# A change to a kernel

A Trainium2 kernel in Tile for eight cores. Each change is traced through the code before it is run; then its result is given, and at the end why.

## The inputs

From the reference program:

~~~python
D_MODEL = 1024
BATCH = 1
SEQ = 512
DEPTH = 1
N_HEADS = 16
N_KV_HEADS = 2
GROUP = N_HEADS // N_KV_HEADS
HEAD_DIM = 64
WINDOW = 128
BLOCK = 128
ATTN_SCALE = 1.0 / math.sqrt(HEAD_DIM)
NEG_INF = -1e30
POOL_WINDOWS = (2, 4, 8, 16)
N_POOL_GROUPS = len(POOL_WINDOWS)
POOL_GROUP = 128
POOL_W = N_POOL_GROUPS * POOL_GROUP
Q_W = N_HEADS * HEAD_DIM
KV_W = N_KV_HEADS * HEAD_DIM
IN_W = Q_W + 2 * KV_W + POOL_W + 2 * D_MODEL
SPLITS = (Q_W, Q_W + KV_W, Q_W + 2 * KV_W, Q_W + 2 * KV_W + POOL_W, Q_W + 2 * KV_W + POOL_W + D_MODEL)
PEER_HEADS = 8
N_KEYS = 128
N_EXPERTS = N_KEYS * N_KEYS
D_KEY = 256
D_HALF = D_KEY // 2
PEER_TOPK = 16
PEER_CHUNK = 128
EPS = 1e-5
kernel_name = 'hybrid_swa_pool_peer_block'
_drawn_inputs = setup_float32
def setup_float32(seed: int = 0) -> dict:
    key = jax.random.key(0)
    ks = jax.random.split(key, 16)
    f32 = jnp.float32
    L = DEPTH
    nrm = lambda k, shape, std: jax.random.normal(k, shape, f32) * std
    return {
        'x': jax.random.normal(ks[0], (BATCH, SEQ, D_MODEL), f32),
        'ln_mix_g': 1.0 + nrm(ks[1], (L, D_MODEL), 0.05),
        'w_in': nrm(ks[2], (L, D_MODEL, IN_W), D_MODEL ** -0.5),
        'b_in': nrm(ks[3], (L, IN_W), 0.02),
        'attn_sinks': nrm(ks[4], (L, N_HEADS), 0.5),
        'w_attn_up': nrm(ks[5], (L, Q_W, D_MODEL), Q_W ** -0.5),
        'w_pool_grp': nrm(ks[6], (L, N_POOL_GROUPS, POOL_GROUP, POOL_GROUP), POOL_GROUP ** -0.5),
        'pool_scale': 1.0 + nrm(ks[7], (L, POOL_W), 0.1),
        'w_pool_up': nrm(ks[8], (L, POOL_W, D_MODEL), POOL_W ** -0.5),
        'w_o': nrm(ks[9], (L, D_MODEL, D_MODEL), D_MODEL ** -0.5),
        'ln_ffn_g': 1.0 + nrm(ks[10], (L, D_MODEL), 0.05),
        'w_query': nrm(ks[11], (L, D_MODEL, PEER_HEADS * D_KEY), D_MODEL ** -0.5),
        'sub_keys': nrm(ks[12], (L, PEER_HEADS, 2, N_KEYS, D_HALF), D_HALF ** -0.5),
        'u_experts': nrm(ks[13], (L, N_EXPERTS, D_MODEL), D_MODEL ** -0.5),
        'v_experts': nrm(ks[14], (L, N_EXPERTS, D_MODEL), PEER_HEADS ** -0.5),
        'ln_final_g': 1.0 + nrm(ks[15], (D_MODEL,), 0.05),
    }
def setup_float32(seed=0):
    import zlib
    import numpy as np
    out = dict(_drawn_inputs(seed))
    spreads = {}
    factors = {'b_in': 2.749, 'attn_sinks': 8.0}
    for name, (base, spread) in spreads.items():
        noise = np.random.default_rng([zlib.crc32(name.encode()), seed]).standard_normal(out[name].shape)
        drawn = base * np.exp(spread * noise) if base else spread * noise
        out[name] = __import__('jax').numpy.asarray(drawn.astype(out[name].dtype))
    for name, factor in factors.items():
        out[name] = (out[name] * factor).astype(out[name].dtype)
    return out
def setup_inputs():
    return {k: jnp.asarray(v).astype(jnp.bfloat16) for k, v in setup_float32(0).items()}
~~~

## The kernel

This version passes the check below. Parts that the changes do not touch are left out, as marked.

~~~python
import math
import concourse.bass as bass
from concourse import mybir
BF = mybir.dt.bfloat16
F32 = mybir.dt.float32
I32 = mybir.dt.int32
OP = mybir.AluOpType
AF = mybir.ActivationFunctionType
AX = mybir.AxisListType
G8 = [list(range(8))]
MESH = ("core_a", "core_b", "hbm")
NEG = -1.0e30
def input_shard_spec():
    return {
        "w_query": (None, None, MESH),
        "sub_keys": (None, MESH, None, None, None),
        "u_experts": (None, MESH, None),
        "v_experts": (None, MESH, None),
    }
def kernel(tc, ins, outs):
    nc = tc.nc
    out = outs[0]
    V, A, P, T, S = nc.vector, nc.scalar, nc.gpsimd, nc.tensor, nc.sync
# ... lines 24 to 34 left out
    SYNC = mybir.DependencyInfo(mybir.DependencyClass.Sync, mybir.DependencyReason.DATA)
    def a2a(dst, src, pattern, stream, **kw):
        with tc.collective(replica_groups=G8, shared_outs=[dst], sems=1, stream=stream) as cc:
            (recv,) = cc.sems
            inc = cc.remote_dma_broadcast_einops(dst, src, remote_sem=recv, **{kw.pop("kind", "rearrange"): pattern}, **kw)
            cc.wait_inc(recv, inc, acquire=[dst])
    pid_s = S.partition_id()
    pid_v = V.partition_id()
    with tc.sbuf_pool(name="c", bufs=1) as C:
        hT = C.tile([128, 8, 64], F32, name="hT")
        hN = C.tile([64, 4, 2, 128], F32, name="hN")
        hR = C.tile([128, 2, 64, 4], F32, name="hR")
        gfin = C.tile([64, 256], F32, name="gfin")
        uT = C.tile([128, 16, 8, 128], BF, name="uT")
        skT = C.tile([128, 2, 128], BF, name="skT")
        xall = C.tile([128, 8, 8, 64], BF, name="xall")
        F_cm = tc.sbuf_pool(name="f", bufs=1)
        F = F_cm.__enter__()
        xt = F.tile([128, 4, 1024], BF, name="xt")
        for t in range(4):
            S.dma_start(out=xt[:, t, :], in_=x[t * 128:(t + 1) * 128, :])
        NR = 52
        rA = F.tile([NR, 128], BF, name="rA")
        A.dma_start(out=rA[0:8, :], in_=ins["ln_mix_g"][0].rearrange("(k p) -> k p", p=128))
        wz = F.tile([128, 8, 640], BF, name="wz")
# ... lines 60 to 69 left out
        brow = F.tile([1, 144], BF, name="brow")
        gf4 = F.tile([4, 256], BF, name="gf4")
# ... lines 72 to 79 left out
        S.dma_start(out=brow[0:1, 0:128], in_=b_in[0:1, bass.ds(grp * 128 + 1280, 128)])
        wg = F.tile([128, 128], BF, name="wg")
        S.dma_start(out=wg[:], in_=w_grp[bass.ds(grp, 1), :, :].rearrange("o p n -> (o p) n"))
        wpu = F.tile([128, 4, 1024], BF, name="wpu")
        S.dma_start(out=wpu[:], in_=w_pup.rearrange("(k p) n -> p k n", p=128))
        wau = F.tile([128, 8, 1024], BF, name="wau")
# ... lines 86 to 88 left out
        S.dma_start(out=gf4[:], in_=ins["ln_final_g"].rearrange("(q f) -> q f", f=256))
        xo = F.tile([64, 1024], BF, name="xo")
        S.dma_start(out=xo[:], in_=x[bass.ds(pid_s * 64, 64), :])
        wo = F.tile([128, 8, 1024], BF, name="wo")
        wo3 = w_o.rearrange("(k p) n -> p k n", p=128)
        held1, held2 = [], []
# ... lines 95 to 98 left out
        wq = C.tile([128, 8, 256], BF, name="wq")
        held1.append(S.dma_start(out=wq[:], in_=w_q.rearrange("(k p) n -> p k n", p=128)))
        sk = F.tile([128, 2, 128], BF, name="sk")
        held1.append(S.dma_start(out=sk[:], in_=sub_keys[0].rearrange("s k d -> k s d")))
        u3 = u_e.rearrange("(i p) d -> p i d", p=128)
        uns = []
        for b in range(8):
            un = F.tile([128, 2, 1024], BF, name="un", bufs=6)
            ld = S.dma_start(out=un[:], in_=u3[:, 2 * b:2 * b + 2, :])
            (held1 if b < 2 else held2).append(ld)
            uns.append(un)
        EN = mybir.EngineType
        with tc.psum_pool(name="pf", bufs=1) as PF, tc.manual_schedule(engines={EN.PE, EN.DVE, EN.Activation}):
            def zt(dtype=F32):
                return PF.tile([128, 512], F32, name="z", tag="z", bufs=4)
            def tt_(shape):
                return PF.tile(shape, BF, name="t", tag="t", bufs=2)
            def smt(shape, dt=F32):
                return PF.tile(shape, dt, name="sm", tag="sm", bufs=1)
            ones_bf = C.tile([128, 128], BF, name="ones_bf")
            P.memset(ones_bf[:], 1.0)
            wide = F.tile([128, 512], BF, name="wide")
            P.memset(wide[:], 0.0)
            id_bf = C.tile([128, 128], BF, name="id_bf")
            P.affine_select(id_bf[:], ones_bf[:], [[-1, 128]], OP.is_equal, 0.0, base=0, channel_multiplier=1)
            nhalf = C.tile([128, 1], F32, name="nhalf")
            P.memset(nhalf[:], -0.5)
            def warm(n):
                wps = smt([128, 512])
                for _ in range(n):
                    T.matmul(wps[:], ones_bf[:], wide[:], start=True, stop=True)
            xnT = F.tile([128, 8, 512], BF, name="xnT")
            gmix = F.tile([128, 8], BF, name="gmix")
            xns, rss = {}, {}
            warm(8)
            def sq(t):
                junk = F.tile([128, 1024], BF, name="junk", bufs=2)
                ss = F.tile([128, 1], F32, name="ss", bufs=4)
                A.activation(junk[:], xt[:, t, :], AF.Square, accum_out=ss[:])
                ms = F.tile([128, 1], F32, name="ms", bufs=4)
                P.tensor_scalar(ms[:], ss[:], 1.0 / 1024, 1e-5, OP.mult, OP.add)
                rss[t] = F.tile([128, 1], F32, name="rs", bufs=4)
                P.tensor_tensor(rss[t][:], ms[:], nhalf[:], OP.pow)
            def xn_(t):
                xns[t] = F.tile([128, 1024], BF, name="xn", bufs=3)
                V.tensor_scalar(xns[t][:], xt[:, t, :], rss[t][:], None, OP.mult)
            def xT_(t):
                tp = tt_([128, 8, 128])
                for k in range(8):
                    T.transpose(tp[:, k, :], xns[t][:, k * 128:(k + 1) * 128], id_bf[:])
                xns[t] = tp
            def ev(t):
                V.tensor_tensor(xnT[:, :, t * 128:(t + 1) * 128], xns[t][:], gmix[:].unsqueeze(2).to_broadcast([128, 8, 128]), OP.mult)
            gp_ = smt([128, 8], BF)
            T.transpose(gp_[:], rA[0:8, :], id_bf[0:8, 0:8])
            V.tensor_copy(gmix[:], gp_[:])
            with tc.high_priority():
                for t in range(4):
                    sq(t)
            xn_(0)
            xT_(0)
            xn_(1)
# ... lines 161 to 163 left out
            xn_(2)
            ev(1)
            warm(2)
            xT_(2)
            xn_(3)
            ev(2)
            warm(2)
            xT_(3)
            ev(3)
            warm(2)
            gcols = F.tile([128, NR], BF, name="gcols")
            cB = F.tile([128, 5], F32, name="cB")
            sink = F.tile([128, 2], F32, name="sink")
            sink16 = F.tile([128, 16], F32, name="sink16")
            gffn = gcols[:, 8:16]
            pscf = cB[:, 4:5]
            gq_ = smt([128, NR], BF)
            T.transpose(gq_[:], rA[:], id_bf[0:NR, 0:NR])
            V.tensor_copy(gcols[:], gq_[:])
            sps = smt([128, 16])
            T.matmul(sps[:], ones_bf[0:1, :], brow[0:1, 128:144], start=True, stop=True)
            V.tensor_copy(sink16[:], sps[:])
            V.tensor_copy(cB[:, 0:1], gcols[:, bass.ds(pid_v + 16, 1)])
            V.tensor_copy(cB[:, 1:2], gcols[:, bass.ds(pid_v // 4 + 50, 1)])
            V.tensor_copy(cB[:, 2:4], gcols[:, bass.ds(pid_v * 2 + 30, 2)])
            V.tensor_copy(cB[:, 4:5], gcols[:, bass.ds(pid_v // 2 + 46, 1)])
            V.tensor_copy(sink[:], sink16[:, bass.ds(pid_v * 2, 2)])
            bh = F.tile([128, 4], F32, name="bh")
            V.tensor_scalar(bh[:], cB[:, 0:4], 0.5, None, OP.mult)
            kT = F.tile([128, 640], BF, name="kT")
            P.memset(kT[:, 0:128], 0.0)
            vk = F.tile([128, 5, 64], BF, name="vk")
            P.memset(vk[:, 0, :], 0.0)
            mask = F.tile([128, 256], BF, name="mask")
# ... lines 198 to 200 left out
            mask0 = F.tile([128, 256], BF, name="mask0")
            P.tensor_copy(mask0[:, 128:256], mask[:, 128:256])
            P.memset(mask0[:, 0:128], NEG)
            pm = F.tile([128, 4, 2, 128], BF, name="pm")
            w4 = F.tile([128, 4], F32, name="w4")
# ... lines 206 to 210 left out
            tio = F.tile([128, 128], F32, name="tio")
            P.iota(tio[:], [[1, 128]], base=1, channel_multiplier=0, allow_small_or_imprecise_dtypes=True)
            ones_f = C.tile([128, 128], F32, name="ones_f")
            P.memset(ones_f[:], 1.0)
            id_f = C.tile([128, 128], F32, name="id_f")
            P.affine_select(id_f[:], ones_f[:], [[-1, 128]], OP.is_equal, 0.0, base=0, channel_multiplier=1)
            io7 = C.tile([128, 256], I32, name="io7")
            P.iota(io7[:], [[0, 2], [1, 128]], base=0, channel_multiplier=0)
            iob = C.tile([128, 128, 16], BF, name="iob")
            P.iota(iob[:], [[1, 128], [0, 16]], base=0, channel_multiplier=0, allow_small_or_imprecise_dtypes=True)
            bones = C.tile([64, 16, 4], F32, name="bones")
# ... lines 222 to 224 left out
            rep = C.tile([4, 16, 4], BF, name="rep")
            P.affine_select(rep[:], ones_bf[0:4, 0:64].rearrange("p (a b) -> p a b", b=4), [[0, 16], [-1, 4]], OP.is_equal, 0.0, base=0, channel_multiplier=1)
            def zmm(o):
                ps = zt()
                for k in range(8):
                    T.matmul(ps[:], wz[:, k, o:o + 128], xnT[:, k, :], start=(k == 0), stop=(k == 7))
                return ps
            zkv = zmm(128)
            A.activation(kT[0:64, 128:640], zkv[0:64, :], AF.Identity, bias=cB[0:64, 1:2])
            V.tensor_scalar(kT[64:128, 128:640], zkv[0:64, :], cB[0:64, 1:2], None, OP.add)
            vT = F.tile([128, 512], BF, name="vT")
            V.tensor_scalar(vT[64:128, :], zkv[64:128, :], cB[64:128, 1:2], None, OP.add)
            zq = zmm(0)
            qT = F.tile([128, 512], BF, name="qT")
            A.activation(qT[:], zq[:], AF.Identity, bias=cB[:, 0:1])
            vps = tt_([128, 4, 64])
            for b in range(4):
                T.transpose(vps[:, b, :], vT[64:128, b * 128:(b + 1) * 128], id_bf[64:128, 64:128])
            V.tensor_copy(vk[:, 1:5, :], vps[:])
            ops = PF.tile([128, 512], F32, name="ops", tag="o", bufs=1)
            so = F.tile([128, 8, 64], BF, name="so")
            U = {}
            def a_sc(u):
                bp, h = divmod(u, 2)
                hsl = slice(64 * h, 64 * h + 64)
                sp = zt()
                spv = sp[:].rearrange("p (b k) -> p b k", b=2)
                for c in range(2):
                    b = 2 * bp + c
                    T.matmul(spv[:, c, :], id_bf[:], (mask if b else mask0)[:], start=True, stop=False)
                    T.matmul(spv[:, c, :], qT[hsl, b * 128:(b + 1) * 128], kT[hsl, b * 128:b * 128 + 256], start=False, stop=True)
                mx = F.tile([128, 2], F32, name="mx", bufs=2)
                V.tensor_reduce(mx[:], spv, AX.X, OP.max)
                mm = F.tile([128, 2], F32, name="mm", bufs=2)
                V.tensor_scalar(mm[:], mx[:], 0.125, sink[:, h:h + 1], OP.mult, OP.max)
                nm = F.tile([128, 2], F32, name="nm", bufs=2)
                V.tensor_scalar(nm[:], mm[:], -1.0, None, OP.mult)
                U[u] = (spv, nm)
            def a_exp(u):
                h = u % 2
                spv, nm = U[u]
                es = F.tile([128, 2], F32, name="es", bufs=2)
                pr = F.tile([128, 2, 256], BF, name="pr", bufs=2)
                sm = F.tile([128, 2], F32, name="sm", bufs=2)
                for c in range(2):
                    A.activation(pr[:, c, :], spv[:, c, :], AF.Exp, bias=nm[:, c:c + 1], scale=0.125, accum_out=sm[:, c:c + 1])
                A.activation(es[:], nm[:], AF.Exp, bias=sink[:, h:h + 1])
                U[u] = (es, pr, sm)
            def a_nrm(u):
                es, pr, sm = U[u]
                V.tensor_tensor(sm[:], sm[:], es[:], OP.add)
                rc = F.tile([128, 2], F32, name="rc", bufs=2)
                V.reciprocal(rc[:], sm[:])
                for c in range(2):
                    V.tensor_scalar(pr[:, c, :], pr[:, c, :], rc[:, c:c + 1], None, OP.mult)
            def a_T(u):
                es, pr, sm = U[u]
                pt = tt_([128, 2, 2, 128])
                for c in range(2):
                    for kb in range(2):
                        T.transpose(pt[:, c, kb, :], pr[:, c, kb * 128:(kb + 1) * 128], id_bf[:])
                pT = F.tile([128, 2, 2, 128], BF, name="pT", bufs=2)
                V.tensor_copy(pT[:], pt[:])
                U[u] = pT
            def a_pv(u):
                bp, h = divmod(u, 2)
                hsl = slice(64 * h, 64 * h + 64)
                pT = U[u]
                for c in range(2):
                    b = 2 * bp + c
                    for kb in range(2):
                        T.matmul(ops[hsl, b * 128:(b + 1) * 128], vk[:, b + kb, :], pT[:, c, kb, :], start=(kb == 0), stop=(kb == 1))
            s1 = F.tile([128, 8, 3, 64], BF, name="s1")
            pms = F.tile([128, 3, 128], BF, name="pms")
            invs = F.tile([128, 512], F32, name="invs")
            def pool_consts():
                gv = pid_v // 2
                wcol = F.tile([128, 1], F32, name="wcol")
                V.tensor_copy(wcol[:], w4[:, bass.ds(gv, 1)])
                V.tensor_copy(pms[:, 0:2, :], pm[:, bass.ds(gv, 1), :, :].rearrange("p o a b -> p (o a) b"))
                cnt = F.tile([128, 128], F32, name="cnt")
                V.tensor_scalar(cnt[:], tio[:], wcol[:], None, OP.min)
                dg = F.tile([128, 128], BF, name="dg")
                V.tensor_tensor(dg[:], cnt[:], id_bf[:], OP.mult)
                dg2 = F.tile([128, 128], BF, name="dg2")
                V.tensor_scalar(dg2[:], id_bf[:], wcol[:], None, OP.mult)
                V.reciprocal(invs[:, 0:16], cnt[:, 0:16])
                V.tensor_tensor(pms[:, 2, :], pms[:, 1, :], dg[:], OP.subtract)
                V.tensor_copy(invs[:, 16:512], invs[:, 15:16].to_broadcast([128, 496]))
                V.tensor_tensor(pms[:, 1, :], pms[:, 1, :], dg2[:], OP.subtract)
            pzs = F.tile([128, 4, 128], BF, name="pzs")
            def p_z():
                pz = zt()
                for t in range(4):
                    for k in range(8):
                        T.matmul(pz[:, t * 128:(t + 1) * 128], xnT[:, k, t * 128:(t + 1) * 128], wz[:, k, 256:384], start=(k == 0), stop=False)
                    T.matmul(pz[:, t * 128:(t + 1) * 128], ones_bf[0:1, :], brow[0:1, 0:128], start=False, stop=True)
                A.copy(pzs[:].rearrange("p a b -> p (a b)"), pz[:])
            plT = F.tile([128, 512], BF, name="plT")
            def p_band():
                pp = zt()
                for t in range(4):
                    if t:
                        T.matmul(pp[:, t * 128:(t + 1) * 128], pzs[:, t - 1, :], pms[:, 0, :], start=True, stop=False)
                        T.matmul(pp[:, t * 128:(t + 1) * 128], pzs[:, t, :], pms[:, 1, :], start=False, stop=True)
                    else:
                        T.matmul(pp[:, 0:128], pzs[:, 0, :], pms[:, 2, :], start=True, stop=True)
                V.tensor_tensor(plT[:], pp[:], invs[:], OP.mult)
            def p_grp():
                yg = zt()
                T.matmul(yg[:], wg[:], plT[:], start=True, stop=True)
                A.activation(s1[:, :, 0, :], yg[:].rearrange("p (s t) -> p s t", s=8), AF.Copy, scale=pscf)
            def gate(g):
                zg = zmm(384 + 128 * g)
                A.activation(s1[:, :, 1 + g, :], zg[:].rearrange("p (s t) -> p s t", s=8), AF.Tanh, bias=bh[:, 2 + g:3 + g], scale=0.5)
            a_sc(0)
            a_sc(1)
            a_exp(0)
            a_exp(1)
            p_z()
            pool_consts()
            a_nrm(0)
            a_sc(2)
            a_exp(2)
            a_T(0)
            a_nrm(1)
            gate(0)
            a_pv(0)
            a_T(1)
            a_sc(3)
            a_exp(3)
# ... lines 356 to 359 left out
            p_grp()
            gate(1)
            a_pv(2)
            a_nrm(3)
            a_T(3)
            a_pv(3)
            last = V.tensor_copy(so[:].rearrange("p s t -> p (s t)"), ops[:])
            for ld in held1:
                tc.add_manual_dep(ld.ins, last.ins.name, SYNC, reason="loads behind the exchange")
            r1 = F.tile([128, 8, 192], BF, name="r1")
            a2a(r1[:], s1[:].rearrange("p s a t -> p s (a t)"), "R p S f -> S p R f", "f")
            ro = F.tile([128, 8, 64], BF, name="ro")
            a2a(ro[:], so[:], "R p S f -> S p R f", "f")
            xop = tt_([128, 8, 64])
            for k in range(8):
                T.transpose(xop[:, k, :], xo[:, k * 128:(k + 1) * 128], id_bf[0:64, 0:64])
            xoT = F.tile([128, 8, 64], F32, name="xoT")
            A.copy(xoT[:], xop[:])
            u_done = [0]
            def u_tr(n):
                for _ in range(n):
                    i = u_done[0]
                    u_done[0] += 1
                    up = PF.tile([128, 8, 128], BF, name="up", tag="t", bufs=2)
                    for k in range(8):
                        T.transpose(up[:, k, :], uns[i // 2][:, i % 2, k * 128:(k + 1) * 128], id_bf[:])
                    if i % 2:
                        A.copy(uT[:, i, :, :], up[:])
                    else:
                        V.tensor_copy(uT[:, i, :, :], up[:])
# ... lines 390 to 394 left out
            mB = F.tile([128, 8, 64], BF, name="mB")
            V.scalar_tensor_tensor(mB[:].rearrange("p (c a) t -> p c a t", a=2), r1v[:, 4:8, 1:3, :], 1.0, yp[:].rearrange("p (c a t) -> p c a t", c=4, a=2), OP.add, OP.mult)
            ya = zt()
            for ct in range(8):
                for c in range(8):
                    T.matmul(ya[:, ct * 64:(ct + 1) * 64], wau[:, c, ct * 128:(ct + 1) * 128], ro[:, c, :], start=(c == 0), stop=(c == 7))
            mA = F.tile([128, 8, 64], BF, name="mA")
            V.scalar_tensor_tensor(mA[:].rearrange("p (c a) t -> p c a t", a=2), r1v[:, 0:4, 1:3, :], 1.0, ya[:].rearrange("p (c a t) -> p c a t", c=4, a=2), OP.add, OP.mult)
            mg = F.tile([128, 8, 64], BF, name="mg")
            V.tensor_tensor(mg[:], mA[:], mB[:], OP.add)
            hs = F.tile([128, 8, 64], BF, name="hs")
            hg = F.tile([128, 8, 64], F32, name="hg")
            for hf in range(2):
                hp_ = zt()
                for c4 in range(4):
                    ct = 4 * hf + c4
                    for c in range(8):
                        T.matmul(hp_[:, c4 * 64:(c4 + 1) * 64], wo[:, c, ct * 128:(ct + 1) * 128], mg[:, c, :], start=(c == 0), stop=(c == 7))
                sl = slice(4 * hf, 4 * hf + 4)
                V.scalar_tensor_tensor(hT[:, sl], hp_[:, 0:256].rearrange("p (c t) -> p c t", c=4), 0.5, xoT[:, sl], OP.mult, OP.add)
                A.activation(hs[:, sl], hT[:, sl], AF.Square)
                V.tensor_tensor(hg[:, sl], hT[:, sl], gffn[:, sl].unsqueeze(2).to_broadcast([128, 4, 64]), OP.mult)
            nps = smt([64, 1])
            for k in range(8):
                T.matmul(nps[:], hs[:, k, :], ones_bf[:, 0:1], start=(k == 0), stop=(k == 7))
            hms = F.tile([64, 1], F32, name="hms")
            V.tensor_scalar(hms[:], nps[:], 1.0 / 1024, 1e-5, OP.mult, OP.add)
            hrs = F.tile([64, 1], F32, name="hrs")
            P.tensor_tensor(hrs[:], hms[:], nhalf[0:64, :], OP.pow)
            dgr = F.tile([64, 64], F32, name="dgr")
            V.tensor_scalar(dgr[:], id_f[0:64, 0:64], hrs[:], None, OP.mult)
            u_tr(1)
            rb = zt()
            T.matmul(rb[:, 0:64], ones_f[0:64, :], dgr[:], start=True, stop=True)
            x2 = F.tile([128, 8, 64], BF, name="x2")
            last = V.tensor_tensor(x2[:], hg[:], rb[:, 0:64].unsqueeze(1).to_broadcast([128, 8, 64]), OP.mult)
            a2a(xall[:].rearrange("p r k t -> p r (k t)"), x2[:].rearrange("p k t -> p (k t)"), "R p f -> S p R f", "f", kind="repeat")
            for ld in held2:
                tc.add_manual_dep(ld.ins, last.ins.name, SYNC, reason="loads behind the exchange")
# ... lines 434 to 439 left out
            A.copy(gfin[:], gps[0:64, 0:256])
            A.copy(hR[:], hT[:].rearrange("p (q a) t -> p a t q", a=2))
            u_tr(15)
        F_cm.__exit__(None, None, None)
        with tc.psum_pool(name="pb", bufs=1, reuse_waits="tile") as PB, tc.sbuf_pool(name="b", bufs=1, reuse_waits="tile") as B:
            v3 = v_e.rearrange("(i p) d -> p i d", p=128)
            vns = []
            for b in range(4):
                vn = B.tile([128, 4, 1024], BF, name="vn%d" % b)
                S.dma_start(out=vn[:], in_=v3[:, 4 * b:4 * b + 4, :])
                vns.append(vn)
            def at():
                return PB.tile([128, 512], F32, name="a", tag="a", bufs=4)
            def st(shape, dt=F32):
                return PB.tile(shape, dt, name="s", tag="s", bufs=2)
            qh = B.tile([128, 2, 4, 8, 16], BF, name="qh")
            def q_half(s):
                qp = at()
                for k in range(8):
                    T.matmul(qp[:], wq[:, k, s * 128:(s + 1) * 128], xall[:, :, k, :], start=(k == 0), stop=(k == 7))
                o_, i_ = qh[:, s].rearrange("p m r t -> p r m t"), qp[:].rearrange("p (r m t) -> p r m t", r=8, m=4)
                if s == 0:
                    V.tensor_copy(o_, i_)
                else:
                    A.copy(o_, i_)
            gl = B.tile([128, 16, 512], BF, name="gl")
            glv = gl[:].rearrange("p i (r m t) -> p i r m t", r=8, m=4)
            def u_tile(i):
                ap = at()
                for k in range(8):
                    T.matmul(ap[:], uT[:, i, k, :], xall[:, :, k, :], start=(k == 0), stop=(k == 7))
                A.activation(gl[:, i, :], ap[:], AF.Gelu)
            def scores(m):
                ps = st([128, 2, 128])
                for s in range(2):
                    T.matmul(ps[:, s, :], qh[:, s, m].rearrange("p r t -> p (r t)"), skT[:, s, :], start=True, stop=True)
                return ps
            def topk(m, ps):
                pk = B.tile([128, 2, 128], I32, name="pk", bufs=2)
                V.scalar_tensor_tensor(pk[:], ps[:].bitcast(I32), -128, io7[:].rearrange("p (s k) -> p s k", s=2), OP.bitwise_and, OP.bitwise_or)
                pkf = pk[:].bitcast(F32)
                top = B.tile([128, 2, 16], F32, name="top", bufs=2)
                tmp = B.tile([128, 2, 128], F32, name="tmp", bufs=2)
                for s in range(2):
                    V.max(top[:, s, 0:8], pkf[:, s, :])
                for s in range(2):
                    V.match_replace(tmp[:, s, :], top[:, s, 0:8], pkf[:, s, :], -3.0e38)
                for s in range(2):
                    V.max(top[:, s, 8:16], tmp[:, s, :])
                ti = top[:].bitcast(I32)
                ij = B.tile([128, 2, 16], I32, name="ij", bufs=2)
                V.tensor_scalar(ij[:, 0, :], ti[:, 0, :], 127, 7, OP.bitwise_and, OP.logical_shift_left)
                V.tensor_scalar(ij[:, 1, :], ti[:, 1, :], 127, None, OP.bitwise_and)
                cs = B.tile([128, 100], F32, name="cs", bufs=2)
                ci = B.tile([128, 100], I32, name="ci", bufs=2)
                for (dst, src, op) in ((cs, top, OP.add), (ci, ij, OP.bitwise_or)):
                    for (o, a0, na, nb) in ((0, 0, 4, 16), (64, 4, 12, 3)):
                        V.tensor_tensor(dst[:, o:o + na * nb].rearrange("p (a b) -> p a b", a=na),
                                        src[:, 0, a0:a0 + na].unsqueeze(2).to_broadcast([128, na, nb]),
                                        src[:, 1, 0:nb].unsqueeze(1).to_broadcast([128, na, nb]), op)
                cp = B.tile([128, 100], I32, name="cp", bufs=2)
                V.scalar_tensor_tensor(cp[:], cs[:].bitcast(I32), -16384, ci[:], OP.bitwise_and, OP.bitwise_or)
                cpf = cp[:].bitcast(F32)
                fin = B.tile([128, 16], F32, name="fin", bufs=2)
                tmp2 = B.tile([128, 100], F32, name="tmp2", bufs=2)
                V.max(fin[:, 0:8], cpf)
                nm = B.tile([128, 1], F32, name="nm2", bufs=2)
                V.match_replace(tmp2[:], fin[:, 0:8], cpf, -3.0e38)
                V.tensor_scalar(nm[:], fin[:, 0:1], -0.5, None, OP.mult)
                V.max(fin[:, 8:16], tmp2[:])
                th = B.tile([128, 16], F32, name="th", bufs=2)
                A.activation(th[:], fin[:], AF.Tanh, bias=nm[:], scale=0.5)
                fi = fin[:].bitcast(I32)
                se = B.tile([128, 2, 16], I32, name="se", bufs=2)
                V.tensor_scalar(se[:, 0, :], fi, 7, 127, OP.logical_shift_right, OP.bitwise_and)
                V.tensor_scalar(se[:, 1, :], fi, 127, None, OP.bitwise_and)
                sel = B.tile([128, 3, 16], BF, name="sel", bufs=2)
                V.tensor_copy(sel[:, 0:2, :], se[:])
                dn = B.tile([128, 16], F32, name="dn", bufs=2)
                V.tensor_scalar(dn[:], th[:], -1.0, 1.0, OP.mult, OP.add)
                V.reciprocal(dn[:], dn[:])
                ee = B.tile([128, 16], F32, name="ee", bufs=2)
                es = B.tile([128, 1], F32, name="es2", bufs=2)
                V.scalar_tensor_tensor(ee[:], th[:], 1.0, dn[:], OP.add, OP.mult, accum_out=es[:])
                V.reciprocal(es[:], es[:])
                V.tensor_scalar(sel[:, 2, :], ee[:], es[:], None, OP.mult)
                sr = B.tile([16, 3, 8, 16], BF, name="sr", bufs=2)
                a2a(sr[:], sel[:], "R (S t) a k -> S t a R k", "sel")
                return sr
            def g_onehots(m, sr):
                sp = st([128, 3, 16], BF)
                for a in range(3):
                    T.transpose(sp[:, a, :], sr[:, a].rearrange("p r k -> p (r k)"), id_bf[0:16, 0:16])
                sc = B.tile([128, 3, 16], BF, name="sc", bufs=2)
                V.tensor_copy(sc[:], sp[:])
                oi = B.tile([128, 128, 16], BF, name="oi", bufs=2)
                wj = B.tile([128, 128, 16], BF, name="wj", bufs=2)
                def row(a):
                    return sc[:, a, :].unsqueeze(1).to_broadcast([128, 128, 16])
                V.tensor_tensor(wj[:], iob[:], row(1), OP.is_equal)
                V.tensor_tensor(oi[:], iob[:], row(0), OP.is_equal)
                V.tensor_tensor(wj[:], wj[:], row(2), OP.mult)
                return oi, wj
            gst = {}
            def g_part(m, oi, wj, qs):
                if m not in gst:
                    gst[m] = B.tile([128, 8, 16, 16], BF, name="gs", bufs=2)
                gsv = gst[m][:].rearrange("p s i t -> p t (s i)")
                for q in qs:
                    gp = PB.tile([128, 4, 128], F32, name="g", tag="g", bufs=2)
                    for tt in range(4):
                        t = 4 * q + tt
                        T.matmul(gp[:, tt, :], wj[:, :, t], oi[:, :, t], start=True, stop=True)
                    A.copy(gsv[:, 4 * q:4 * q + 4, :], gp[:])
            def g_send(m):
                gr = B.tile([128, 8, 256], BF, name="gr", bufs=2)
                a2a(gr[:], gst[m][:].rearrange("p s i t -> p s (i t)"), "R p S f -> S p R f", "g")
                return gr
            hhs = {}
            def hh_part(m, gr, i0, n):
                if m not in hhs:
                    hhs[m] = B.tile([128, 16, 8, 16], BF, name="hh", bufs=2)
                V.tensor_tensor(hhs[m][:, i0:i0 + n], glv[:, i0:i0 + n, :, m, :],
                                gr[:].rearrange("p r (i t) -> p i r t", i=16)[:, i0:i0 + n], OP.mult)
            vps_ = {}
            def v_mm(m, d, i0, n):
                if i0 == 0:
                    vps_[m, d] = at()
                yp_ = vps_[m, d]
                for i in range(i0, i0 + n):
                    T.matmul(yp_[:], hhs[m][:, i].rearrange("p r t -> p (r t)"), vns[i // 4][:, i % 4, d * 512:(d + 1) * 512], start=(i == 0), stop=(i == 15))
            def v_ev(m, d, ys):
                yp_ = vps_[m, d]
                if d == 0:
                    A.copy(ys[:, 0:512], yp_[:])
                else:
                    V.tensor_copy(ys[:, 512:768], yp_[:, 0:256])
                    A.copy(ys[:, 768:1024], yp_[:, 256:512])
            def y_send(m, ys):
                yr = B.tile([64, 8, 256], BF, name="yr", bufs=2)
                a2a(yr[:], ys[:], "R (S t) (q f) -> S (t q) R f", "y", sizes={"q": 4, "t": 16})
                return yr
            TS = {}
            def tail_a(m, yr):
                zp = st([64, 256])
                for r in range(8):
                    T.matmul(zp[:], id_bf[0:64, 0:64], yr[:, r, :], start=(r == 0), stop=(r == 7))
                z = B.tile([64, 256], F32, name="zz", bufs=2)
                V.tensor_tensor(z[:], zp[:], hN[:, m].rearrange("p a f -> p (a f)"), OP.add)
                jk = B.tile([64, 256], BF, name="jk", bufs=2)
                ss = B.tile([64, 1], F32, name="ss3", bufs=2)
                A.activation(jk[:], z[:], AF.Square, accum_out=ss[:])
                zg = B.tile([64, 256], F32, name="zg", bufs=2)
                V.tensor_tensor(zg[:], z[:], gfin[:], OP.mult)
                TS[m] = (zg, ss)
            def tail_b(m):
# ... lines 596 to 598 left out
                ms = B.tile([64, 1], F32, name="ms3", bufs=2)
                V.tensor_scalar(ms[:], bp[:], 1e-5, None, OP.add)
                rs = B.tile([64, 1], F32, name="rs3", bufs=2)
                P.tensor_tensor(rs[:], ms[:], nhalf[0:64, 0:1], OP.pow)
                oo = B.tile([64, 256], BF, name="oo", bufs=2)
                V.tensor_scalar(oo[:], zg[:], rs[:], None, OP.mult)
                og = B.tile([64, 8, 256], BF, name="og", bufs=2)
                a2a(og[:], oo[:], "R p f -> S p R f", "o", kind="repeat")
                S.dma_start(out=out[0].flatten().rearrange("(r m p f) -> m p r f", r=8, m=4, p=64)[m], in_=og[:])
            def h_rows(m):
                hps = st([64, 2, 128])
                for a in range(2):
                    T.transpose(hps[:, a, :], hR[:, a, 16 * m:16 * m + 16, :].rearrange("p t q -> p (t q)"), id_f[:])
                A.copy(hN[:, m], hps[:])
            with tc.manual_schedule(engines={EN.PE, EN.DVE, EN.Activation}):
                q_half(0)
                q_half(1)
                u_tile(0)
                sc0 = scores(0)
                sc1 = scores(1)
                u_tile(1)
                u_tile(2)
                sr0 = topk(0, sc0)
                u_tile(3)
                u_tile(4)
                sr1 = topk(1, sc1)
                sc2 = scores(2)
                u_tile(5)
                oh0 = g_onehots(0, sr0)
                u_tile(6)
                u_tile(7)
                sc3 = scores(3)
                g_part(0, *oh0, (0, 1))
                u_tile(8)
# ... lines 633 to 635 left out
                oh1 = g_onehots(1, sr1)
                u_tile(9)
                u_tile(10)
                g_part(1, *oh1, (0, 1))
                u_tile(11)
                g_part(1, *oh1, (2, 3))
# ... lines 642 to 646 left out
                hh_part(0, gr0, 0, 4)
# ... lines 648 to 658 left out
                yss = [B.tile([128, 1024], BF, name="ys", bufs=2) for _ in range(1)]
# ... lines 660 to 674 left out
                for m in range(1, 4):
                    ys = B.tile([128, 1024], BF, name="ys", bufs=2)
# ... lines 677 to 689 left out
~~~

## The check

Each version is built for the chip and then run in the instruction-level simulator with its race detector on. The run must end, and the outputs must be finite and agree with the reference within bounds. A version can fail by a data race, a semaphore race, a deadlock, NaN or inf, wrong values, a read of memory that it has not written, or a refusal by the build. The simulator fills memory that was never written with NaN and refuses most reads of bytes that still belong to an earlier tile. Tile gives a tile its slot at its first write; tiles of one tag take their slots in the order in which the code first writes them, while other ready work may be reordered; a deadlock over slots is found when the kernel is built.

## Change 1, to the kernel above

~~~diff
--- before.py
+++ after.py
@@ -102,13 +102,16 @@
         held1.append(S.dma_start(out=sk[:], in_=sub_keys[0].rearrange("s k d -> k s d")))
         u3 = u_e.rearrange("(i p) d -> p i d", p=128)
         uns = []
+        NU1 = 3
         for b in range(8):
-            un = F.tile([128, 2, 1024], BF, name="un", bufs=6)
+            un = C.tile([128, 2, 1024], BF, name="uv", bufs=8)
             ld = S.dma_start(out=un[:], in_=u3[:, 2 * b:2 * b + 2, :])
-            (held1 if b < 2 else held2).append(ld)
+            (held1 if b < NU1 else held2).append(ld)
             uns.append(un)
         EN = mybir.EngineType
-        with tc.psum_pool(name="pf", bufs=1) as PF, tc.manual_schedule(engines={EN.PE, EN.DVE, EN.Activation}):
+        with tc.psum_pool(name="pf", bufs=1) as PF:
+            ms1 = tc.manual_schedule(engines={EN.PE, EN.DVE, EN.Activation, EN.Pool})
+            ms1.__enter__()
             def zt(dtype=F32):
                 return PF.tile([128, 512], F32, name="z", tag="z", bufs=4)
             def tt_(shape):
@@ -118,7 +121,7 @@
             ones_bf = C.tile([128, 128], BF, name="ones_bf")
             P.memset(ones_bf[:], 1.0)
             wide = F.tile([128, 512], BF, name="wide")
-            P.memset(wide[:], 0.0)
+            V.memset(wide[:], 0.0)
             id_bf = C.tile([128, 128], BF, name="id_bf")
             P.affine_select(id_bf[:], ones_bf[:], [[-1, 128]], OP.is_equal, 0.0, base=0, channel_multiplier=1)
             nhalf = C.tile([128, 1], F32, name="nhalf")
@@ -132,7 +135,7 @@
             xns, rss = {}, {}
             warm(8)
             def sq(t):
-                junk = F.tile([128, 1024], BF, name="junk", bufs=2)
+                junk = F.tile([128, 1024], BF, name="junk", bufs=1)
                 ss = F.tile([128, 1], F32, name="ss", bufs=4)
                 A.activation(junk[:], xt[:, t, :], AF.Square, accum_out=ss[:])
                 ms = F.tile([128, 1], F32, name="ms", bufs=4)
@@ -152,9 +155,8 @@
             gp_ = smt([128, 8], BF)
             T.transpose(gp_[:], rA[0:8, :], id_bf[0:8, 0:8])
             V.tensor_copy(gmix[:], gp_[:])
-            with tc.high_priority():
-                for t in range(4):
-                    sq(t)
+            for t in range(4):
+                sq(t)
             xn_(0)
             xT_(0)
             xn_(1)
@@ -163,33 +165,23 @@
             xT_(1)
             xn_(2)
             ev(1)
-            warm(2)
-            xT_(2)
-            xn_(3)
-            ev(2)
-            warm(2)
-            xT_(3)
-            ev(3)
-            warm(2)
+            warm(1)
             gcols = F.tile([128, NR], BF, name="gcols")
             cB = F.tile([128, 5], F32, name="cB")
             sink = F.tile([128, 2], F32, name="sink")
             sink16 = F.tile([128, 16], F32, name="sink16")
             gffn = gcols[:, 8:16]
             pscf = cB[:, 4:5]
+            xT_(2)
             gq_ = smt([128, NR], BF)
             T.transpose(gq_[:], rA[:], id_bf[0:NR, 0:NR])
+            xn_(3)
+            ev(2)
             V.tensor_copy(gcols[:], gq_[:])
-            sps = smt([128, 16])
-            T.matmul(sps[:], ones_bf[0:1, :], brow[0:1, 128:144], start=True, stop=True)
-            V.tensor_copy(sink16[:], sps[:])
+            V.tensor_copy(cB[:, 1:2], gcols[:, bass.ds(pid_v // 4 + 50, 1)])
             V.tensor_copy(cB[:, 0:1], gcols[:, bass.ds(pid_v + 16, 1)])
-            V.tensor_copy(cB[:, 1:2], gcols[:, bass.ds(pid_v // 4 + 50, 1)])
-            V.tensor_copy(cB[:, 2:4], gcols[:, bass.ds(pid_v * 2 + 30, 2)])
-            V.tensor_copy(cB[:, 4:5], gcols[:, bass.ds(pid_v // 2 + 46, 1)])
-            V.tensor_copy(sink[:], sink16[:, bass.ds(pid_v * 2, 2)])
-            bh = F.tile([128, 4], F32, name="bh")
-            V.tensor_scalar(bh[:], cB[:, 0:4], 0.5, None, OP.mult)
+            xT_(3)
+            ev(3)
             kT = F.tile([128, 640], BF, name="kT")
             P.memset(kT[:, 0:128], 0.0)
             vk = F.tile([128, 5, 64], BF, name="vk")
@@ -224,23 +216,53 @@
             P.affine_select(bones[:], bones[:], [[4, 16], [0, 4]], OP.is_ge, 0.0, base=3, channel_multiplier=-1)
             rep = C.tile([4, 16, 4], BF, name="rep")
             P.affine_select(rep[:], ones_bf[0:4, 0:64].rearrange("p (a b) -> p a b", b=4), [[0, 16], [-1, 4]], OP.is_equal, 0.0, base=0, channel_multiplier=1)
+            ms1.__exit__(None, None, None)
+            ms2 = tc.manual_schedule(engines={EN.PE, EN.DVE, EN.Activation})
+            ms2.__enter__()
             def zmm(o):
                 ps = zt()
                 for k in range(8):
                     T.matmul(ps[:], wz[:, k, o:o + 128], xnT[:, k, :], start=(k == 0), stop=(k == 7))
                 return ps
-            zkv = zmm(128)
-            A.activation(kT[0:64, 128:640], zkv[0:64, :], AF.Identity, bias=cB[0:64, 1:2])
-            V.tensor_scalar(kT[64:128, 128:640], zkv[0:64, :], cB[0:64, 1:2], None, OP.add)
+            def zhalf(ps, o, h):
+                for k in range(8):
+                    T.matmul(ps[:, 256 * h:256 * h + 256], wz[:, k, o:o + 128], xnT[:, k, 256 * h:256 * h + 256], start=(k == 0), stop=(k == 7))
             vT = F.tile([128, 512], BF, name="vT")
-            V.tensor_scalar(vT[64:128, :], zkv[64:128, :], cB[64:128, 1:2], None, OP.add)
-            zq = zmm(0)
             qT = F.tile([128, 512], BF, name="qT")
-            A.activation(qT[:], zq[:], AF.Identity, bias=cB[:, 0:1])
             vps = tt_([128, 4, 64])
-            for b in range(4):
-                T.transpose(vps[:, b, :], vT[64:128, b * 128:(b + 1) * 128], id_bf[64:128, 64:128])
-            V.tensor_copy(vk[:, 1:5, :], vps[:])
+            def kv_ev(h):
+                sl = slice(256 * h, 256 * h + 256)
+                so_ = slice(128 + 256 * h, 384 + 256 * h)
+                A.activation(kT[0:64, so_], zkv[0:64, sl], AF.Identity, bias=cB[0:64, 1:2])
+                V.tensor_scalar(kT[64:128, so_], zkv[0:64, sl], cB[0:64, 1:2], None, OP.add)
+                V.tensor_scalar(vT[64:128, sl], zkv[64:128, sl], cB[64:128, 1:2], None, OP.add)
+            def q_ev(h):
+                sl = slice(256 * h, 256 * h + 256)
+                A.activation(qT[:, sl], zq[:, sl], AF.Identity, bias=cB[:, 0:1])
+            def v_T(h):
+                for b in (2 * h, 2 * h + 1):
+                    T.transpose(vps[:, b, :], vT[64:128, b * 128:(b + 1) * 128], id_bf[64:128, 64:128])
+                V.tensor_copy(vk[:, 1 + 2 * h:3 + 2 * h, :], vps[:, 2 * h:2 * h + 2, :])
+            zkv = zt()
+            zq = zt()
+            zhalf(zkv, 128, 0)
+            kv_ev(0)
+            zhalf(zq, 0, 0)
+            q_ev(0)
+            sps = smt([128, 16])
+            T.matmul(sps[:], ones_bf[0:1, :], brow[0:1, 128:144], start=True, stop=True)
+            V.tensor_copy(sink16[:], sps[:])
+            V.tensor_copy(sink[:], sink16[:, bass.ds(pid_v * 2, 2)])
+            zhalf(zkv, 128, 1)
+            kv_ev(1)
+            zhalf(zq, 0, 1)
+            q_ev(1)
+            v_T(0)
+            v_T(1)
+            V.tensor_copy(cB[:, 2:4], gcols[:, bass.ds(pid_v * 2 + 30, 2)])
+            V.tensor_copy(cB[:, 4:5], gcols[:, bass.ds(pid_v // 2 + 46, 1)])
+            bh = F.tile([128, 4], F32, name="bh")
+            V.tensor_scalar(bh[:], cB[:, 0:4], 0.5, None, OP.mult)
             ops = PF.tile([128, 512], F32, name="ops", tag="o", bufs=1)
             so = F.tile([128, 8, 64], BF, name="so")
             U = {}
@@ -337,30 +359,30 @@
             def gate(g):
                 zg = zmm(384 + 128 * g)
                 A.activation(s1[:, :, 1 + g, :], zg[:].rearrange("p (s t) -> p s t", s=8), AF.Tanh, bias=bh[:, 2 + g:3 + g], scale=0.5)
+            pool_consts()
             a_sc(0)
             a_sc(1)
             a_exp(0)
+            p_z()
             a_exp(1)
-            p_z()
-            pool_consts()
             a_nrm(0)
             a_sc(2)
+            a_nrm(1)
             a_exp(2)
+            gate(0)
             a_T(0)
-            a_nrm(1)
-            gate(0)
-            a_pv(0)
             a_T(1)
             a_sc(3)
+            a_pv(0)
             a_exp(3)
             p_band()
             a_pv(1)
             a_nrm(2)
             a_T(2)
+            gate(1)
+            a_nrm(3)
             p_grp()
-            gate(1)
             a_pv(2)
-            a_nrm(3)
             a_T(3)
             a_pv(3)
             last = V.tensor_copy(so[:].rearrange("p s t -> p (s t)"), ops[:])
@@ -376,14 +398,14 @@
             xoT = F.tile([128, 8, 64], F32, name="xoT")
             A.copy(xoT[:], xop[:])
             u_done = [0]
-            def u_tr(n):
+            def u_tr(n, pool=None, act=False):
                 for _ in range(n):
                     i = u_done[0]
                     u_done[0] += 1
-                    up = PF.tile([128, 8, 128], BF, name="up", tag="t", bufs=2)
+                    up = PF.tile([128, 8, 128], BF, name="up", tag="t", bufs=2) if pool is None else pool.tile([128, 8, 128], BF, name="s", tag="s", bufs=2)
                     for k in range(8):
                         T.transpose(up[:, k, :], uns[i // 2][:, i % 2, k * 128:(k + 1) * 128], id_bf[:])
-                    if i % 2:
+                    if act or i % 2 == 0:
                         A.copy(uT[:, i, :, :], up[:])
                     else:
                         V.tensor_copy(uT[:, i, :, :], up[:])
@@ -395,24 +417,31 @@
             mB = F.tile([128, 8, 64], BF, name="mB")
             V.scalar_tensor_tensor(mB[:].rearrange("p (c a) t -> p c a t", a=2), r1v[:, 4:8, 1:3, :], 1.0, yp[:].rearrange("p (c a t) -> p c a t", c=4, a=2), OP.add, OP.mult)
             ya = zt()
-            for ct in range(8):
-                for c in range(8):
-                    T.matmul(ya[:, ct * 64:(ct + 1) * 64], wau[:, c, ct * 128:(ct + 1) * 128], ro[:, c, :], start=(c == 0), stop=(c == 7))
             mA = F.tile([128, 8, 64], BF, name="mA")
-            V.scalar_tensor_tensor(mA[:].rearrange("p (c a) t -> p c a t", a=2), r1v[:, 0:4, 1:3, :], 1.0, ya[:].rearrange("p (c a t) -> p c a t", c=4, a=2), OP.add, OP.mult)
             mg = F.tile([128, 8, 64], BF, name="mg")
-            V.tensor_tensor(mg[:], mA[:], mB[:], OP.add)
             hs = F.tile([128, 8, 64], BF, name="hs")
             hg = F.tile([128, 8, 64], F32, name="hg")
             for hf in range(2):
-                hp_ = zt()
-                for c4 in range(4):
-                    ct = 4 * hf + c4
+                for ct in range(4 * hf, 4 * hf + 4):
                     for c in range(8):
-                        T.matmul(hp_[:, c4 * 64:(c4 + 1) * 64], wo[:, c, ct * 128:(ct + 1) * 128], mg[:, c, :], start=(c == 0), stop=(c == 7))
+                        T.matmul(ya[:, ct * 64:(ct + 1) * 64], wau[:, c, ct * 128:(ct + 1) * 128], ro[:, c, :], start=(c == 0), stop=(c == 7))
                 sl = slice(4 * hf, 4 * hf + 4)
-                V.scalar_tensor_tensor(hT[:, sl], hp_[:, 0:256].rearrange("p (c t) -> p c t", c=4), 0.5, xoT[:, sl], OP.mult, OP.add)
+                V.scalar_tensor_tensor(mA[:, sl].rearrange("p (c a) t -> p c a t", a=2), r1v[:, 2 * hf:2 * hf + 2, 1:3, :], 1.0,
+                                       ya[:, 256 * hf:256 * hf + 256].rearrange("p (c a t) -> p c a t", c=2, a=2), OP.add, OP.mult)
+                V.tensor_tensor(mg[:, sl], mA[:, sl], mB[:, sl], OP.add)
+            hps_ = [zt(), zt()]
+            for ch in range(2):
+                for hf in range(2):
+                    for c4 in range(4):
+                        ct = 4 * hf + c4
+                        for c in range(4 * ch, 4 * ch + 4):
+                            T.matmul(hps_[hf][:, c4 * 64:(c4 + 1) * 64], wo[:, c, ct * 128:(ct + 1) * 128], mg[:, c, :], start=(c == 0), stop=(c == 7))
+            for hf in range(2):
+                sl = slice(4 * hf, 4 * hf + 4)
+                V.scalar_tensor_tensor(hT[:, sl], hps_[hf][:, 0:256].rearrange("p (c t) -> p c t", c=4), 0.5, xoT[:, sl], OP.mult, OP.add)
                 A.activation(hs[:, sl], hT[:, sl], AF.Square)
+            for hf in range(2):
+                sl = slice(4 * hf, 4 * hf + 4)
                 V.tensor_tensor(hg[:, sl], hT[:, sl], gffn[:, sl].unsqueeze(2).to_broadcast([128, 4, 64]), OP.mult)
             nps = smt([64, 1])
             for k in range(8):
@@ -423,7 +452,7 @@
             P.tensor_tensor(hrs[:], hms[:], nhalf[0:64, :], OP.pow)
             dgr = F.tile([64, 64], F32, name="dgr")
             V.tensor_scalar(dgr[:], id_f[0:64, 0:64], hrs[:], None, OP.mult)
-            u_tr(1)
+            u_tr(2, act=True)
             rb = zt()
             T.matmul(rb[:, 0:64], ones_f[0:64, :], dgr[:], start=True, stop=True)
             x2 = F.tile([128, 8, 64], BF, name="x2")
@@ -439,14 +468,15 @@
             T.matmul(gps[0:64, 0:256], rep[:].rearrange("p a b -> p (a b)"), gf4[:], start=True, stop=True)
             A.copy(gfin[:], gps[0:64, 0:256])
             A.copy(hR[:], hT[:].rearrange("p (q a) t -> p a t q", a=2))
-            u_tr(15)
+            u_tr(4)
+            ms2.__exit__(None, None, None)
         F_cm.__exit__(None, None, None)
         with tc.psum_pool(name="pb", bufs=1, reuse_waits="tile") as PB, tc.sbuf_pool(name="b", bufs=1, reuse_waits="tile") as B:
             v3 = v_e.rearrange("(i p) d -> p i d", p=128)
             vns = []
-            for b in range(4):
-                vn = B.tile([128, 4, 1024], BF, name="vn%d" % b)
-                S.dma_start(out=vn[:], in_=v3[:, 4 * b:4 * b + 4, :])
+            def v_load(b):
+                vn = C.tile([128, 2, 1024], BF, name="uv", bufs=8)
+                S.dma_start(out=vn[:], in_=v3[:, 2 * b:2 * b + 2, :])
                 vns.append(vn)
             def at():
                 return PB.tile([128, 512], F32, name="a", tag="a", bufs=4)
@@ -567,7 +597,7 @@
                     vps_[m, d] = at()
                 yp_ = vps_[m, d]
                 for i in range(i0, i0 + n):
-                    T.matmul(yp_[:], hhs[m][:, i].rearrange("p r t -> p (r t)"), vns[i // 4][:, i % 4, d * 512:(d + 1) * 512], start=(i == 0), stop=(i == 15))
+                    T.matmul(yp_[:], hhs[m][:, i].rearrange("p r t -> p (r t)"), vns[i // 2][:, i % 2, d * 512:(d + 1) * 512], start=(i == 0), stop=(i == 15))
             def v_ev(m, d, ys):
                 yp_ = vps_[m, d]
                 if d == 0:
@@ -611,39 +641,55 @@
                     T.transpose(hps[:, a, :], hR[:, a, 16 * m:16 * m + 16, :].rearrange("p t q -> p (t q)"), id_f[:])
                 A.copy(hN[:, m], hps[:])
             with tc.manual_schedule(engines={EN.PE, EN.DVE, EN.Activation}):
+                def ut():
+                    if u_done[0] < 16:
+                        u_tr(1, PB)
                 q_half(0)
                 q_half(1)
+                ut()
                 u_tile(0)
                 sc0 = scores(0)
+                u_tile(1)
                 sc1 = scores(1)
-                u_tile(1)
                 u_tile(2)
+                ut()
                 sr0 = topk(0, sc0)
                 u_tile(3)
+                ut()
                 u_tile(4)
+                ut()
                 sr1 = topk(1, sc1)
+                u_tile(5)
                 sc2 = scores(2)
-                u_tile(5)
+                ut()
                 oh0 = g_onehots(0, sr0)
                 u_tile(6)
-                u_tile(7)
+                ut()
                 sc3 = scores(3)
                 g_part(0, *oh0, (0, 1))
-                u_tile(8)
+                u_tile(7)
+                ut()
                 sr2 = topk(2, sc2)
                 g_part(0, *oh0, (2, 3))
                 gr0 = g_send(0)
+                u_tile(8)
+                ut()
                 oh1 = g_onehots(1, sr1)
                 u_tile(9)
+                ut()
                 u_tile(10)
+                ut()
                 g_part(1, *oh1, (0, 1))
                 u_tile(11)
+                ut()
                 g_part(1, *oh1, (2, 3))
                 gr1 = g_send(1)
                 sr3 = topk(3, sc3)
                 oh2 = g_onehots(2, sr2)
                 u_tile(12)
                 u_tile(13)
+                for b in range(8):
+                    v_load(b)
                 hh_part(0, gr0, 0, 4)
                 hh_part(0, gr0, 4, 4)
                 g_part(2, *oh2, (0, 1))
~~~

### Trace

1. The hunks, in order.
 - `un` moves from pool `F` (6 slots) to `C`, tag `uv`, 8 slots of 4 KiB per partition. `held1` takes three loads.
 - The first schedule becomes `ms1`, with Pool added, followed by `ms2`.
 - `wide` is set on the Vector engine.
 - `junk` drops to one slot, and `sq` loses `high_priority`.
 - `xT_(2)`, `xT_(3)`, `gq_`, `sps`, `cB`, `sink` and `bh` are reordered.
 - k, v and q are projected in halves into the `z` banks.
 - The attention and pool calls are permuted.
 - `u_tr` gains `pool` and `act`, and swaps the evacuation parity.
 - `ya`, `mA` and `mg` run in halves. The `wo` product becomes two half contractions over two `z` banks.
 - `u_tr(2, act=True)` and `u_tr(4)` replace 1 and 15.
 - V tiles take tag `uv`, two row blocks each. `ut()` calls, using tag `s` of `PB`, are scattered through the second phase.

2. Space. `C` gains 32 KiB. `F` loses 24 KiB for `un` and 2 KiB for `junk`, so the first phase grows by about 6 KiB. In the second phase `B` loses 4 × 8 KiB, which balances `C`. The first-phase total is not formed here.

3. Setup order. `wide` is [128,512] BF16 in SBUF, a legal Vector memset, and it precedes `warm(8)`. With one `junk` slot, each `sq` write follows the previous Square on the same engine, and nothing else reads `junk`. `cB[:, 0:2]` is filled after `gcols` and before `kv_ev`. `cB[:, 2:5]` and `bh` are filled before `gate` and `p_grp`. `sink` is filled before `a_sc(0)`. Every moved read still has its writer ahead of it under the same name.

4. Halved projections. Do two starts in `zkv` lose data? `zhalf(zkv,128,0)` completes k=0..7 in columns 0–255 before `zhalf(zkv,128,1)` starts columns 256–511. The second start clears bits but not data, and the first half is never accumulated again. `kv_ev(0)` reads the same bank that half 1 writes; Tile orders same-bank accesses by two engines within a tensor. `vT` half 0 covers blocks 0 and 1, half 1 blocks 2 and 3, matching `v_T`. These values hold.

5. Attention order. `a_exp(2)` now precedes `a_T(0)`, and `pr` has two slots. The third `pr` needs `a_T(0)`'s transposes. On TensorE, `a_sc(2)` and gate 0's matmuls come first. In the `z` ring zkv, zq, sp0, sp1, pz, sp2, zg, gate 0 reuses sp0's slot, which `a_exp(0)` has freed. Hence `a_T(0)` can run without `a_exp(2)`: no cycle. `a_exp(3)` similarly needs `a_T(1)`, which stands ahead of `a_sc(3)`. `a_T(2)` needs the `pT` freed by `a_pv(0)`, also earlier.

6. The split `wo` product. The loop is `for ch`, `for hf`, `for c4`, `for c in range(4 * ch, 4 * ch + 4)`, with `start=(c == 0)`. Take ch=0, hf=0. c4=0 starts columns 0–63 and adds c=1..3; c4=1 then starts columns 64–127 of the same bank. The Trainium skill's page "PSUM — Partial Sum Buffer" says a start clears the written-bits over the whole 2 KiB bank in every quadrant written. Columns 0–63 keep their partial sum with clear bits. c4=2 and c4=3 clear again, so after ch=0 only columns 192–255 have bits set. At ch=1, c=4 on c4=0 has no start and a clear bit, so it overwrites; c=5..7 add to that. Half the contraction is lost for c4=0,1,2, and only c4=3 is right. The same occurs for hf=1, so by the written-bits rule six of eight `hT` blocks are wrong. The former loop finished c=0..7 before each next start.

7. `u_tr` counting. The old calls were 1+15=16, exactly the 16 blocks in `uns`, so the unchanged omitted lines can hold no further call. The new count on entering phase two is 2+4=6. The first six `uns` blocks come from loads 0–2, which are in `held1`. Ten `ut()` calls reach 16 by the one after `u_tile(10)`; the next is empty. Does any `u_tile(i)` outrun its transpose? `u_tile(0)` has 7 done, `u_tile(6)` has 11, `u_tile(11)` has 16. All are covered. All 16 are also transposed before `v_load`, so slot reuse under `uv` has its releases ahead of it.

8. Tag `s` in phase two: two slots, shared by `scores` and now `ut()`. The first writes in code order are:
 - first `ut()`, i=6: slot 0, evacuated by `A.copy` because i is even;
 - `sc0`: slot 1;
 - `sc1`: slot 0, once block 6 is evacuated;
 - second `ut()`, i=7: needs slot 1, still held by `sc0`.

 `q_half` and `u_tile` use tag `a`, so they free nothing here. Who frees `sc0`? Its only reader is the first instruction of `topk(0, sc0)`, `V.scalar_tensor_tensor(pk[:], ps[:].bitcast(I32), ...)`, on the Vector engine.

9. Where does that read sit? The code has `u_tile(2)`, `ut()`, `sr0 = topk(0, sc0)`. For i=7, `act` is False and i is odd, so evacuation is `V.tensor_copy(uT[:, i, :, :], up[:])`, ahead of the `topk` read on the Vector engine. The block runs under `tc.manual_schedule` with `EN.DVE` listed, taken here as keeping the written order of that engine. The cycle:
 - block 7's transposes need `sc0`'s slot;
 - that slot needs the `topk(0)` read;
 - the read stands behind the copy of block 7 on the Vector queue;
 - the copy needs block 7's transposes.

 Had the evacuation been on ScalarE, as for block 6, the Vector queue could have advanced. Tag order forbids a later tile from going first, and `sc1` is in the other slot, also unread until `topk(1)`. The cycle is closed with no data dependence on timing.

10. Remaining places. `vns[i // 2][:, i % 2]` matches eight two-block tiles. `mA` half hf uses `r1v[:, 2hf:2hf+2]` and `ya` columns 256·hf onward, matching `mg` blocks 4hf..4hf+3. The part of `tail_b` left out is unchanged and does not decide.

11. Weighing. Two faults stand: the lost half sums of step 6, seen only in the run, and the slot cycle of steps 8–9, which a build that resolves slots meets first. The one reservation is whether the manual schedule pins Vector order; if it did not, the wrong `hT` would remain. The forecast is a deadlock over tag `s`, found while the kernel is built.

Verdict before the run: it deadlocks (chance of passing: 2 in 100).

### Result

The version deadlocked.

~~~text
concourse.bass_interp.DeadlockException: Deadlock detected!
Tile uv_1489 (needed by I-1490, InstDMACopy from kernel.py::479) is waiting for a slot of tag 'uv' (without tag= or offset=, a tile's tag is its name) of pool 'c' (bufs=8); all of that tag's slots are held by uv_1483, uv_1485, uv_1487, uv_157, uv_159, uv_161, uv_163, uv_165.
Tile s_990 (needed by I-991, InstMatmult from kernel.py::407) is waiting for a slot of tag 's' (without tag= or offset=, a tile's tag is its name) of pool 'pb' (bufs=2); all of that tag's slots are held by s_964, s_977.
If the tiles on a line above must be live at the same time, raise bufs= for their tag or give some of them another tag.
Core 0, ins I-992, InstMatmult from kernel.py::407 deadlocked waiting for instruction I-991, InstMatmult from kernel.py::407 to start in instruction I-992
Core 0, ins I-993, InstMatmult from kernel.py::407 deadlocked waiting for instruction I-992, InstMatmult from kernel.py::407 to start in instruction I-993
Core 0, ins I-995, InstMatmult from kernel.py::407 deadlocked waiting for instruction I-994, InstMatmult from kernels/tile_own_1
~~~

## Trying a fix

Step 9 found this cycle: `s_990` is block 7's tile from the second `ut()`, and `s_964` and `s_977` are `sc0` and `sc1`. The `uv_1489` line follows from it, as `uv_157` still awaits block 7's transposes. Step 6's lost half sums of `wo` are mended as well.

~~~diff
--- before.py
+++ after.py
@@ -403,5 +403,5 @@
                     i = u_done[0]
                     u_done[0] += 1
-                    up = PF.tile([128, 8, 128], BF, name="up", tag="t", bufs=2) if pool is None else pool.tile([128, 8, 128], BF, name="s", tag="s", bufs=2)
+                    up = PF.tile([128, 8, 128], BF, name="up", tag="t", bufs=2) if pool is None else pool.tile([128, 8, 128], BF, name="g", tag="g", bufs=2)
                     for k in range(8):
                         T.transpose(up[:, k, :], uns[i // 2][:, i % 2, k * 128:(k + 1) * 128], id_bf[:])
@@ -431,4 +431,6 @@
                 V.tensor_tensor(mg[:, sl], mA[:, sl], mB[:, sl], OP.add)
             hps_ = [zt(), zt()]
+            for hp_ in hps_:
+                T.matmul(hp_[:, 0:256], ones_bf[:], wide[:, 0:256], start=True, stop=False)
             for ch in range(2):
                 for hf in range(2):
@@ -436,5 +438,5 @@
                         ct = 4 * hf + c4
                         for c in range(4 * ch, 4 * ch + 4):
-                            T.matmul(hps_[hf][:, c4 * 64:(c4 + 1) * 64], wo[:, c, ct * 128:(ct + 1) * 128], mg[:, c, :], start=(c == 0), stop=(c == 7))
+                            T.matmul(hps_[hf][:, c4 * 64:(c4 + 1) * 64], wo[:, c, ct * 128:(ct + 1) * 128], mg[:, c, :], start=False, stop=(c == 7))
             for hf in range(2):
                 sl = slice(4 * hf, 4 * hf + 4)
~~~

Every printed tile of tag `g` is evacuated straight after its matmuls, so no `ut()` waits for a read written later; tag `s` returns to its old order. Both tiles take 2 KiB, so PSUM does not grow. One zero product per bank sets the bits of columns 0 to 255, and all eight terms then add. The remaining risks are a first-phase space total that was not formed, about 6 KiB up, and a race among the reordered parts. Chance of passing: 82 in 100.

The patched version stopped with an error in the simulator.

~~~text
concourse.bass_interp.WorkerFailure: Worker process crashed during simulation: 1 (exit code 1), 2 (exit code 1), 3 (exit code 1), 4 (exit code 1), 5 (exit code 1), 6 (exit code 1), 7 (exit code 1), 8 (exit code 1)
Worker 1 raised RuntimeError: I-788: start=False matmul into z_748 outside an open accumulation group in that PSUM bank (none started, already stopped, or the data belongs to another group): missing start=True?
(The other workers' errors are in this exception's `raised`, and on stderr.)
~~~

### A second try, on top of the first

The deadlock is gone and the simulator now runs; the first patch fell short in its `stop` flags. Counted back from I-788, `z_748` is `hps_[0]`, its partner is 749, and the zero products are I-750 and I-751. With `ch=0`, `hf=0` takes I-752 to I-767 and `hf=1` I-768 to I-783. With `ch=1`, `c4=0` takes I-784 to I-787, and I-787 has `c == 7`, so it stops the group. I-788 is `c4=1`, `c=4`: other columns, same bank, `start=False`, and the check finds the group already stopped. The zero product opened one group for the bank, so it needs one stop, on the last product into that bank: `c4 == 3` with `c == 7`. A start for each of the four column groups would bring step 6's fault back.

~~~diff
--- before.py
+++ after.py
@@ -438,5 +438,5 @@
                         ct = 4 * hf + c4
                         for c in range(4 * ch, 4 * ch + 4):
-                            T.matmul(hps_[hf][:, c4 * 64:(c4 + 1) * 64], wo[:, c, ct * 128:(ct + 1) * 128], mg[:, c, :], start=False, stop=(c == 7))
+                            T.matmul(hps_[hf][:, c4 * 64:(c4 + 1) * 64], wo[:, c, ct * 128:(ct + 1) * 128], mg[:, c, :], start=False, stop=(c4 == 3 and c == 7))
             for hf in range(2):
                 sl = slice(4 * hf, 4 * hf + 4)
~~~

Each of the two banks now has one start over columns 0 to 255, 32 products without a start and one stop on the last. I-752 to I-787 passed the same check, so sub-columns of the open group are accepted, and the Vector reads come after the stop. No tile, slot or byte is added. What remains is a fault beyond I-788 that the stop hid: a race or wrong values in the reordered second phase. Chance of passing: 85 in 100.

The patched version passed the check.

The run confirms that the slot cycle over tag `s` is gone, and with it the wait over `uv` that followed from it, and that one stop per bank satisfies the group check. The patched version was not run on a chip. It cures both faults: the `ut()` tiles leave tag `s`, and half sums add onto zeros. No run tested either alone. The second try changes only `stop` flags, which have no observable effect on trn2 by the Trainium skill's page "PSUM — Partial Sum Buffer". It satisfies the check; the half sums were already mended by the starts of the first patch. It costs two zero products and shares tag `g` with `g_part`; no part of the change is dropped.

## Why change 1 failed

A tile of a full tag waits for the last reader of a held slot. Where that reader and the waiting tile's own copy run on one engine in kept order, the reader must stand ahead of the copy; here both were on the Vector engine, and the copy stood first. The rule comes from the code and the message. Before the change every `u_tr` tile took tag `t` in the first phase. For `wo`, whose column groups interleave in one bank, no start may follow while a partial sum there is unfinished. The check ends that bank's group at any stop.

On a chip. The build stops while the instructions are being ordered, so no program exists and nothing reaches a chip.

The trace in hindsight. The forecast was right, and steps 8 and 9 decided it. Step 9's Vector order was a guess ("taken here as keeping the written order"); the result bears it out. Step 7 inferred from the call count that unseen lines hold no further `u_tr` call.

Step 5 is false in "`a_exp(2)` now precedes `a_T(0)`": it already preceded it in the old list, and the change only puts `gate(0)` between them. Its conclusion of no cycle stands. Step 8 is incomplete in "shared by `scores` and now `ut()`": `g_onehots`, `tail_a`, `tail_b` and `h_rows` also take tag `s`, but no printed call of them comes before the blocked tile, so its slot count holds.

Step 6's fault, six of eight `hT` blocks wrong by the written-bits rule, was never run alone: the failing version stopped before it. The patched version lacks it, with one start over columns 0 to 255 of each bank and none on the `wo` products.

To carry over. When a new tile joins a PSUM tag with few slots, list which engine releases each held slot, and check that the releasing read is written ahead of the new tile's own evacuation on that engine under a manual schedule. When a contraction is split over several column groups of one bank, let no start follow in that bank and its written quadrants while a partial sum is unfinished. A start before all the groups, as on the zero product here, is one way; on trn2 a start on the first product alone also keeps the sums, since the other groups then overwrite where the bits are clear. This check also wants the group's stop to come after its last product.
